# Output accumulator bank of the attention pair stage: one PSUM tile instead of two halves, with the matching PE waits on ACT's reads

A Trainium2 kernel in raw Bass, reviewed for correctness before it was run.

## The reference

~~~python
import jax, jax.numpy as jnp
from jax import lax
import numpy as np
D_MODEL = 1024
BATCH = 1
SEQ = 1024
DEPTH = 1
DEC_BATCH = 8
DEC_SEQ = 16
PAST_LEN = 512
CHUNK = 64
Q_BLOCK = 128
EPS = 1e-6
M_HEAD_DIM = 64
M_INNER = D_MODEL
M_HEADS = M_INNER // M_HEAD_DIM
M_GROUPS = 4
M_HPG = M_HEADS // M_GROUPS
M_STATE = 128
CONV_W = 4
CONV_DIM = M_INNER + 2 * M_GROUPS * M_STATE
SB_HEAD_DIM = 64
SB_HEADS = D_MODEL // SB_HEAD_DIM
SB_WIDTH = SB_HEADS * SB_HEAD_DIM
SB_SCALE = SB_HEAD_DIM ** -0.5
D_FF = -(-8 * D_MODEL // (3 * 256)) * 256
PLE_DIM = 256
OFF_Z = 0
OFF_XBC = OFF_Z + M_INNER
OFF_DT = OFF_XBC + CONV_DIM
OFF_Q = OFF_DT + M_HEADS
OFF_K = OFF_Q + SB_WIDTH
OFF_V = OFF_K + SB_WIDTH
OFF_GA = OFF_V + SB_WIDTH
OFF_GB = OFF_GA + D_MODEL
IN_COLS = OFF_GB + D_MODEL
kernel_name = "ssd_stickbreaking_gated_hybrid_step"
def rmsnorm(x, g):
    xf = x.astype(jnp.float32)
    xf = xf * lax.rsqrt(jnp.mean(xf * xf, axis=-1, keepdims=True) + EPS)
    return (xf * g.astype(jnp.float32)).astype(x.dtype)
def ssd_scan(x, dt, a_head, b_mat, c_mat, h0):
    bsz, L = x.shape[0], x.shape[1]
    q = L if L <= CHUNK else CHUNK
    nc = L // q
    x = x.reshape(bsz, nc, q, M_GROUPS, M_HPG, M_HEAD_DIM)
    dt = dt.reshape(bsz, nc, q, M_GROUPS, M_HPG)
    bm = b_mat.reshape(bsz, nc, q, M_GROUPS, M_STATE)
    cm = c_mat.reshape(bsz, nc, q, M_GROUPS, M_STATE)
    acum = jnp.cumsum(dt * a_head, axis=2)
    causal = jnp.tril(jnp.ones((q, q), dtype=bool))[None, None, :, :, None, None]
    seg = acum[:, :, :, None] - acum[:, :, None, :]
    decay = jnp.exp(jnp.where(causal, seg, -jnp.inf))
    cb = jnp.einsum('bclgn,bcsgn->bclsg', cm, bm)
    y_diag = jnp.einsum('bclsg,bclsgr,bcsgr,bcsgrp->bclgrp', cb, decay, dt, x)
    decay_end = jnp.exp(acum[:, :, -1:] - acum)
    states = jnp.einsum('bclgn,bclgr,bclgrp->bcgrpn', bm, decay_end * dt, x)
    chunk_decay = jnp.exp(acum[:, :, -1])
    def step(h, inp):
        s_c, d_c = inp
        return d_c[..., None, None] * h + s_c, h
    h_last, h_in = lax.scan(step, h0, (jnp.moveaxis(states, 1, 0), jnp.moveaxis(chunk_decay, 1, 0)))
    h_in = jnp.moveaxis(h_in, 0, 1)
    y_off = jnp.einsum('bclgn,bcgrpn,bclgr->bclgrp', cm, h_in, jnp.exp(acum))
    y = (y_diag + y_off).reshape(bsz, L, M_GROUPS, M_HPG, M_HEAD_DIM)
    return y, h_last
def sb_block(qb, qpos, k, v):
    kpos = jnp.arange(k.shape[2])
    z = jnp.einsum('bhtd,bhsd->bhts', qb, k) * SB_SCALE
    mask = (kpos[None, :] < qpos[:, None])[None, None]
    log_keep = jnp.where(mask, jax.nn.log_sigmoid(-z), 0.0)
    after = lax.cumsum(log_keep, axis=3, reverse=True) - log_keep
    w = jnp.where(mask, jnp.exp(jax.nn.log_sigmoid(z) + after), 0.0)
    return jnp.einsum('bhts,bhsd->bhtd', w, v)
def sb_attention(q, k, v, q_offset):
    bsz, nh, lq, hd = q.shape
    qpos = q_offset + jnp.arange(lq)
    if lq <= Q_BLOCK:
        return sb_block(q, qpos, k, v)
    nb = lq // Q_BLOCK
    qb = jnp.moveaxis(q.reshape(bsz, nh, nb, Q_BLOCK, hd), 2, 0)
    out = lax.map(lambda a: sb_block(a[0], a[1], k, v), (qb, qpos.reshape(nb, Q_BLOCK)))
    return jnp.moveaxis(out, 0, 2).reshape(bsz, nh, lq, hd)
def hybrid_layer(x, p, past_k, past_v, conv_hist, h0, norm_mix_g, w_in, conv_w, conv_b, dt_bias,
                 a_log, d_skip, mnorm_g, w_a, w_b, w_out, norm_ffn_g, w_gate, w_up, w_down,
                 norm_ple_g, w_ple_gate, w_ple):
    f32 = jnp.float32
    bsz, L, _ = x.shape
    h = rmsnorm(x, norm_mix_g)
    proj = h @ w_in
    z = proj[..., OFF_Z:OFF_XBC]
    xbc_raw = proj[..., OFF_XBC:OFF_DT]
    dt_raw = proj[..., OFF_DT:OFF_Q]
    q = proj[..., OFF_Q:OFF_K].reshape(bsz, L, SB_HEADS, SB_HEAD_DIM).transpose(0, 2, 1, 3)
    k = proj[..., OFF_K:OFF_V].reshape(bsz, L, SB_HEADS, SB_HEAD_DIM).transpose(0, 2, 1, 3)
    v = proj[..., OFF_V:OFF_GA].reshape(bsz, L, SB_HEADS, SB_HEAD_DIM).transpose(0, 2, 1, 3)
    gate_a = proj[..., OFF_GA:OFF_GB]
    gate_b = proj[..., OFF_GB:IN_COLS]
    xpad = jnp.concatenate([conv_hist.astype(xbc_raw.dtype), xbc_raw], axis=1)
    new_conv = xpad[:, xpad.shape[1] - (CONV_W - 1):]
    xbc = lax.conv_general_dilated(xpad, conv_w[:, None, :].astype(xpad.dtype), (1,), 'VALID',
                                   dimension_numbers=('NWC', 'WIO', 'NWC'),
                                   feature_group_count=CONV_DIM) + conv_b
    xbc = jax.nn.silu(xbc.astype(f32))
    xs = xbc[..., :M_INNER].reshape(bsz, L, M_GROUPS, M_HPG, M_HEAD_DIM)
    bm = xbc[..., M_INNER:M_INNER + M_GROUPS * M_STATE].reshape(bsz, L, M_GROUPS, M_STATE)
    cm = xbc[..., M_INNER + M_GROUPS * M_STATE:].reshape(bsz, L, M_GROUPS, M_STATE)
    dt = jax.nn.softplus(dt_raw.astype(f32) + dt_bias.astype(f32)).reshape(bsz, L, M_GROUPS, M_HPG)
    a_head = -jnp.exp(a_log.astype(f32)).reshape(M_GROUPS, M_HPG)
    h0g = h0.astype(f32).reshape(bsz, M_GROUPS, M_HPG, M_HEAD_DIM, M_STATE)
    y, h_last = ssd_scan(xs, dt, a_head, bm, cm, h0g)
    y = y + d_skip.astype(f32).reshape(M_GROUPS, M_HPG)[:, :, None] * xs
    y = (y.reshape(bsz, L, M_INNER) * jax.nn.silu(z.astype(f32))).reshape(bsz, L, M_GROUPS, M_INNER // M_GROUPS)
    y = y * lax.rsqrt(jnp.mean(y * y, axis=-1, keepdims=True) + EPS)
    y = y.reshape(bsz, L, M_INNER) * mnorm_g.astype(f32)
    branch_a = y.astype(x.dtype) @ w_a
    new_ssm = h_last.reshape(bsz, M_HEADS, M_HEAD_DIM, M_STATE)
    k_all = jnp.concatenate([past_k.astype(k.dtype), k], axis=2)
    v_all = jnp.concatenate([past_v.astype(v.dtype), v], axis=2)
    o = sb_attention(q.astype(f32), k_all.astype(f32), v_all.astype(f32), past_k.shape[2])
    o = o.transpose(0, 2, 1, 3).reshape(bsz, L, SB_WIDTH).astype(x.dtype)
    branch_b = o @ w_b
    merged = jax.nn.sigmoid(gate_a) * branch_a + jax.nn.sigmoid(gate_b) * branch_b
    x = x + merged @ w_out
    hf = rmsnorm(x, norm_ffn_g)
    x = x + (jax.nn.silu(hf @ w_gate) * (hf @ w_up)) @ w_down
    g = jax.nn.sigmoid(rmsnorm(x, norm_ple_g) @ w_ple_gate)
    x = x + g * (p.astype(x.dtype) @ w_ple)
    return x, k, v, new_conv, new_ssm
def setup_inputs(seed: int = 0) -> dict:
    key = jax.random.key(seed)
    ks = jax.random.split(key, 32)
    nrm = lambda k, s, sc: jax.random.normal(k, s, jnp.float32) * sc
    dt0 = jnp.exp(jax.random.uniform(ks[12], (DEPTH, M_HEADS), jnp.float32, np.log(1e-3), np.log(1e-1)))
    return {
        "x_prompt": nrm(ks[0], (BATCH, SEQ, D_MODEL), 1.0),
        "x_sample": nrm(ks[1], (DEC_BATCH, DEC_SEQ, D_MODEL), 1.0),
        "cache_k": nrm(ks[2], (DEPTH, DEC_BATCH, SB_HEADS, PAST_LEN, SB_HEAD_DIM), 1.0),
        "cache_v": nrm(ks[3], (DEPTH, DEC_BATCH, SB_HEADS, PAST_LEN, SB_HEAD_DIM), 1.0),
        "state_conv": nrm(ks[4], (DEPTH, DEC_BATCH, CONV_W - 1, CONV_DIM), 1.0),
        "state_ssm": nrm(ks[5], (DEPTH, DEC_BATCH, M_HEADS, M_HEAD_DIM, M_STATE), 0.1),
        "p_prompt": nrm(ks[6], (DEPTH, BATCH, SEQ, PLE_DIM), 1.0),
        "p_sample": nrm(ks[7], (DEPTH, DEC_BATCH, DEC_SEQ, PLE_DIM), 1.0),
        "norm_mix_g": 1.0 + nrm(ks[8], (DEPTH, D_MODEL), 0.02),
        "w_in": nrm(ks[9], (DEPTH, D_MODEL, IN_COLS), D_MODEL ** -0.5),
        "conv_w": nrm(ks[10], (DEPTH, CONV_W, CONV_DIM), CONV_W ** -0.5),
        "conv_b": nrm(ks[11], (DEPTH, CONV_DIM), 0.02),
        "dt_bias": dt0 + jnp.log(-jnp.expm1(-dt0)),
        "a_log": jnp.log(jax.random.uniform(ks[13], (DEPTH, M_HEADS), jnp.float32, 1.0, 16.0)),
        "d_skip": 1.0 + nrm(ks[14], (DEPTH, M_HEADS), 0.1),
        "mnorm_g": 1.0 + nrm(ks[15], (DEPTH, M_INNER), 0.02),
        "w_a": nrm(ks[16], (DEPTH, M_INNER, D_MODEL), M_INNER ** -0.5),
        "w_b": nrm(ks[17], (DEPTH, SB_WIDTH, D_MODEL), SB_WIDTH ** -0.5),
        "w_out": nrm(ks[18], (DEPTH, D_MODEL, D_MODEL), D_MODEL ** -0.5),
        "norm_ffn_g": 1.0 + nrm(ks[19], (DEPTH, D_MODEL), 0.02),
        "w_gate": nrm(ks[20], (DEPTH, D_MODEL, D_FF), D_MODEL ** -0.5),
        "w_up": nrm(ks[21], (DEPTH, D_MODEL, D_FF), D_MODEL ** -0.5),
        "w_down": nrm(ks[22], (DEPTH, D_FF, D_MODEL), D_FF ** -0.5),
        "norm_ple_g": 1.0 + nrm(ks[23], (DEPTH, D_MODEL), 0.02),
        "w_ple_gate": nrm(ks[24], (DEPTH, D_MODEL, D_MODEL), D_MODEL ** -0.5),
        "w_ple": nrm(ks[25], (DEPTH, PLE_DIM, D_MODEL), PLE_DIM ** -0.5),
        "final_norm_g": 1.0 + nrm(ks[26], (D_MODEL,), 0.02),
    }
def reference(x_prompt, x_sample, cache_k, cache_v, state_conv, state_ssm, p_prompt, p_sample,
              norm_mix_g, w_in, conv_w, conv_b, dt_bias, a_log, d_skip, mnorm_g, w_a, w_b, w_out,
              norm_ffn_g, w_gate, w_up, w_down, norm_ple_g, w_ple_gate, w_ple, final_norm_g):
    bp = x_prompt.shape[0]
    xp, xs = x_prompt, x_sample
    kp_l, vp_l, cp_l, sp_l = [], [], [], []
    ks_l, vs_l, cs_l, ss_l = [], [], [], []
    for i in range(DEPTH):
        w = (norm_mix_g[i], w_in[i], conv_w[i], conv_b[i], dt_bias[i], a_log[i], d_skip[i], mnorm_g[i],
             w_a[i], w_b[i], w_out[i], norm_ffn_g[i], w_gate[i], w_up[i], w_down[i],
             norm_ple_g[i], w_ple_gate[i], w_ple[i])
        empty_kv = jnp.zeros((bp, SB_HEADS, 0, SB_HEAD_DIM), xp.dtype)
        zero_conv = jnp.zeros((bp, CONV_W - 1, CONV_DIM), xp.dtype)
        zero_ssm = jnp.zeros((bp, M_HEADS, M_HEAD_DIM, M_STATE), jnp.float32)
        xp, kp, vp, cp, sp = hybrid_layer(xp, p_prompt[i], empty_kv, empty_kv, zero_conv, zero_ssm, *w)
        xs, k_s, v_s, c_s, s_s = hybrid_layer(xs, p_sample[i], cache_k[i], cache_v[i], state_conv[i], state_ssm[i], *w)
        kp_l.append(kp); vp_l.append(vp); cp_l.append(cp); sp_l.append(sp)
        ks_l.append(k_s); vs_l.append(v_s); cs_l.append(c_s); ss_l.append(s_s)
    y_prompt = rmsnorm(xp, final_norm_g)
    y_sample = rmsnorm(xs, final_norm_g)
    return (y_prompt, y_sample,
            jnp.stack(kp_l), jnp.stack(vp_l), jnp.stack(cp_l), jnp.stack(sp_l),
            jnp.stack(ks_l), jnp.stack(vs_l), jnp.stack(cs_l), jnp.stack(ss_l))
_drawn_inputs = setup_inputs
def setup_inputs(seed=0):
    import zlib
    import numpy as np
    out = dict(_drawn_inputs(seed))
    spreads = {}
    factors = {'mnorm_g': 5.996,
     'norm_ffn_g': 4.679,
     'norm_ple_g': 64.0,
     'final_norm_g': 7.829,
     'cache_k': 2.865}
    for name, (base, spread) in spreads.items():
        noise = np.random.default_rng([zlib.crc32(name.encode()), seed]).standard_normal(out[name].shape)
        drawn = base * np.exp(spread * noise) if base else spread * noise
        out[name] = __import__('jax').numpy.asarray(drawn.astype(out[name].dtype))
    for name, factor in factors.items():
        out[name] = (out[name] * factor).astype(out[name].dtype)
    return out
~~~

## The kernel before

This version failed with a data race:

~~~text
PsumBankConflict: PSUM bank conflict (core 0): PE WRITE(o) and the earlier Activation READ(o) both use PSUM bank 7, partitions 0-31, and nothing orders them: the earlier instruction is Activation instruction #65 and engine PE is only synchronized with Activation instructions through #64. Two engines may not access one 2048-byte PSUM bank within the same 32-partition quadrant at the same time, reads included and whether or not their bytes overlap (here partitions 0-127 on Activation and 0-63 on PE): the bank is one single-ported RAM per partition and the hardware does not arbitrate. On trn2 the NEFF runs to completion and NRT reports TRAINIUM_NC_ERROR_TYPE_PSUM_COLLISION (NRT_EXEC_COMPLETED_WITH_ERR, code 1004), a colliding read can return corrupted data and a colliding Activation or DVE write is mostly dropped; measured for every pairing of a PE write, an Activation read or write and a DVE read or write in one block, clean across quadrants and across banks. Order the two with a semaphore wait, or put them on different banks. (neuron-cc's scheduler fences such pairs, in a pass concourse does not run; Tile serializes the accesses to each PSUM bank.)
Prior Instruction I-5239 : ACT Activation wait:S[o_st]>=R[Activation_tmp_5236] out=[dt.float32@o_t_set:[[1152, 128], [1, 128]]] in=[dt.float32@o_set:[[512, 128], [1, 128]], 0, 1, 0] func=ActivationFunctionType.Copy  update:S[o_read]++1
[cut]
~~~

Parts that the change does not touch are left out, as marked.

~~~python
import numpy as np
from contextlib import ExitStack
import concourse.bass as bass
from concourse import mybir
from concourse.alu_op_type import AluOpType as ALU
F32 = mybir.dt.float32
F32R = mybir.dt.float32r
BF16 = mybir.dt.bfloat16
ACT = mybir.ActivationFunctionType
ds = bass.ds
D, SEQ, NB, TD, PAST = 1024, 1024, 8, 16, 512
EPS = 1e-6
NEG = -1e30
P = 128
KT = D // P
ROWS = SEQ + NB * TD
RT = ROWS // P
RBN = 384
NRB = ROWS // RBN
PT = SEQ // P
HD, NH, NG, HPG, NS = 64, 16, 4, 4, 128
XBC = D + 2 * NG * NS
DFF = 2816
FT = DFF // P
PLE = 256
OFF_Z = 0
OFF_XBC = OFF_Z + D
OFF_DT = OFF_XBC + XBC
OFF_Q = OFF_DT + NH
OFF_K = OFF_Q + D
OFF_V = OFF_K + D
OFF_GA = OFF_V + D
OFF_GB = OFF_GA + D
SB_SCALE = HD ** -0.5
CT = XBC // P
HEAD = 4
START, DMA_HEAD = 1, 16
V_MIX, V_CW, V_CB, V_MN, V_FFN, V_PLE, V_ALL = 0, 8, 72, 88, 96, 104, 112
# ... lines 39 to 64 left out
class WeightStream:
    def __init__(self, S):
        self.S = S
    def load(self, sp, u0, per, i, src):
        S = self.S
# ... lines 70 to 72 left out
    def split_hi(self, act, u0, per, i, last_block):
        S = self.S
# ... lines 75 to 77 left out
    def split_lo(self, dve, u0, per, i, last_block):
        S = self.S
# ... lines 80 to 111 left out
def stage_prologue(nc, S, A, first_tiles):
    with ExitStack() as ctx:
        def sb(name, shape, dt=F32):
            return ctx.enter_context(nc.sbuf_tensor(name, shape, dt))
# ... lines 116 to 124 left out
        pt = [ctx.enter_context(nc.psum_tensor(f"x_t{n}", [P, KT, P], F32)) for n in range(3)]
        pv = ctx.enter_context(nc.psum_tensor("vec_t", [P, V_ALL], F32))
# ... lines 127 to 132 left out
        with nc.Block() as block:
# ... lines 134 to 193 left out
            def _(act):
# ... lines 195 to 197 left out
                act.nop().then_inc(S.gg_done, HEAD)
                act.nop().then_inc(S.o_read, HEAD)
                def square(r):
                    act.wait_ge(x_in[r], 16)
# ... lines 202 to 287 left out
DU = double_units()
ND = len(DU)
# ... lines 290 to 295 left out
UNITS = [u for d in range(ND) for u in units_of(d)]
NU = len(UNITS)
LAG = 3
STEPS = ND + LAG
SLOTS = 2 * STEPS
S_AT = [d for d in range(ND) if DU[d][0] == "s"]
U_OLD = [2 * d + 1 for d in S_AT]
CACHE_AT = {0: 0, 1: 1, 2: 2, 3: 3, 8: 4, 9: 5, 10: 6, 11: 7}
TURN_AT = {d + LAG + 1: j for j, d in enumerate(S_AT)}
O_BANKS = [("p", t) for t in range(5)] + [("s", 0), ("p", 5), ("p", 6), ("s", 1), ("p", 7)]
NO = len(O_BANKS)
def o_bank(d):
    return O_BANKS.index(DU[d][:2])
def left_of(u):
# ... lines 310 to 323 left out
FILL = {False: fill_slots(12), True: fill_slots(6)}
# ... lines 325 to 331 left out
BLOCKS_AT = {last: block_steps(last) for last in (False, True)}
# ... lines 333 to 335 left out
        for m in range(6):
            out[block_slot(False, m) + 1].append(("kv"[m // 3], m % 3))
    return out
ROWS_AT = {last: rows_slots(last) for last in (False, True)}
def tp_events(last):
    ev = []
    for s in range(STEPS):
        if s in CACHE_AT:
            ev.append(("cache", CACHE_AT[s]))
        if s in TURN_AT:
            ev.append(("o", TURN_AT[s]))
        ev += ROWS_AT[last][2 * s]
        ev += ROWS_AT[last][2 * s + 1]
        if 0 <= s - 1 < ND:
            ev += [("w", 2 * s - 2), ("w", 2 * s - 1)]
    return ev
KV = [(x, rb) for x in "kv" for rb in range(3)]
TP = {last: tp_events(last) for last in (False, True)}
NTP = len(TP[False])
TP_PAIRS = len(KV) + NTP * (NH // 2 - 1) + len(TP[True])
STAGE_OF = (1, 0, 1, 0, 1, 0, None, None, None, 0, 1, 0)
class Turn:
    def __init__(self, i, par, last=False):
        self.i, self.par, self.last = i, par, last
    def tp(self, ev):
        return HEAD + len(KV) + NTP * self.i + TP[self.last].index(ev) + 1
    def bank_free(self, ev):
        return self.tp(ev) - (3 if TP[self.last].index(ev) >= 2 else 2)
    def unit(self, u):
        return HEAD + NU * self.i + u + 1
def stage_pairs(nc, S, A, b0, u0, tiles, next_tiles):
    N = NH // 2
    assert NTP % 3 == 2 and NO % 2 == 0 and NU % 4 == 0 and N % 2 == 0, (NTP, NO, NU)
    with ExitStack() as ctx:
        def sb(name, shape, dt=F32):
            return ctx.enter_context(nc.sbuf_tensor(name, shape, dt))
        sem = S.sem
        q_hi, q_lo = sb("q_hi", [P, ROWS], F32R), sb("q_lo", [P, ROWS], F32R)
        k_hi = [sb(f"k_hi{n}", [P, ROWS], F32R) for n in range(2)]
        k_lo = [sb(f"k_lo{n}", [P, ROWS], F32R) for n in range(2)]
        k_new = [sb(f"k_new{n}", [P, P]) for n in range(2)]
        q_diag = sb("q_diag", [P, NB, 2, TD])
        stage = [sb(f"qkv_stage{n}", [P, RBN]) for n in range(2)]
        kv_out = [sb(f"kv_out{n}", [P, 3, P]) for n in range(2)]
        v_rows = S.v_rows
        keep = [sb(f"keep{n}", [P, 512]) for n in range(2)]
        wgt = [sb(f"wgt{n}", [P, 512]) for n in range(4)]
        left = [sb(f"left{n}", [P, SEQ + 1]) for n in range(2)]
        w_t = [sb(f"w_t{n}", [P, 4, P]) for n in range(4)]
        kc = sb("k_cache", [P, 4, 4, 2, HD])
        vc = sb("v_cache", [P, 4, 2, 4, HD])
        kc_t = sb("k_cache_t", [P, 4, PAST])
        o_t = sb("o_t", [P, ROWS])
        o_s = sb("o_sample", [P, P])
        gate = [sb(f"gate{n}", [P, RBN]) for n in range(2)]
        def bank(name):
            return ctx.enter_context(nc.psum_tensor(name, [P, 512], F32))
        acc = [bank("acc0"), bank("acc1")]
        zb = [bank("z0"), bank("z1")]
        tp = [bank("tp0"), bank("tp1"), bank("tp2")]
        both = bank("o")
        ob = [both[:, n * P:(n + 1) * P] for n in range(2)]
        kc_in, vc_in, o_stored = sem("kc_in"), sem("vc_in"), sem("o_st")
        kv_stored = [sem(f"kv_st{n}") for n in range(2)]
        gate_stored = [sem(f"gt_st{n}") for n in range(3)]
        new_done, packed, zeroed, v_turned = sem("new_done"), sem("packed"), sem("zeroed"), sem("v_turned")
        k_out = A.new_k_prompt[0, 0], A.new_k_sample[0]
        v_out = A.new_v_prompt[0, 0], A.new_v_sample[0]
        PRE_BLOCKS, PRE_TILES = 9, 3
        def b_end(i, m):
            return HEAD + b0 + PRE_BLOCKS + 12 * i + m + 1
        def pre_end(m):
            return HEAD + b0 + m + 1
        def pre_tp(ev):
            return HEAD + KV.index(ev) + 1
        def turns(fori):
            with fori(0, N // 2 - 1) as q:
                for par in range(2):
                    yield Turn(2 * q + par, par)
            yield Turn(N - 2, 0)
            yield Turn(N - 1, 1, True)
        per_m = [3, 3, 2 + NB] * 2
        KV0 = 16 * sum(per_m[m] for m in range(6) if m % 2 == 0)
        KV1 = 16 * sum(per_m[m] for m in range(6) if m % 2 == 1)
        def kv_before(p, m):
            return (KV1 if m % 2 else KV0) * p + 16 * sum(per_m[n] for n in range(m) if n % 2 == m % 2)
        with nc.Block() as block:
            @block.sync
            def _(sp):
                for s in (o_stored, *kv_stored, *gate_stored):
                    sp.nop().then_inc(s, DMA_HEAD)
                def cache_k(i, j, free):
                    if free is not None:
                        sp.wait_ge(S.tp_done, free)
                    for n in range(4):
                        for s in range(4):
                            src = A.cache_k[0, 4 * j + n, ds(2 * i, 2)].rearrange("h (s p) d -> s p h d", s=4)[s]
                            sp.dma_start(kc[:, n, s, :, :], src).then_inc(kc_in, 16)
                def cache_v(t, j):
                    sp.wait_ge(S.av_done, t.unit(U_OLD[0]) if j else HEAD + NU * t.i)
                    for n in range(4):
                        sp.dma_start(vc[:, n, :, :, :].rearrange("p h s d -> p h (s d)"),
                                     A.cache_v[0, 4 * j + n, ds(2 * t.i, 2)].rearrange("h (p s) d -> p h (s d)", s=4))\
                          .then_inc(vc_in, 16)
                def store_rows(p, m, drained):
                    sp.wait_ge(S.tp_drained, drained)
                    src = kv_out[m % 2]
                    prompt, sample = (k_out, v_out)[m // 3]
                    n = 3 if m % 3 < 2 else 2
                    for r in range(n):
                        s0 = (m % 3) * RBN + r * P
                        sp.dma_start(prompt[ds(2 * p, 2), s0:s0 + P, :].rearrange("h p d -> p h d"),
                                     src[:, r, :].rearrange("p (h d) -> p h d", h=2)).then_inc(kv_stored[m % 2], 16)
                    if n == 2:
                        for b in range(NB):
                            sp.dma_start(sample[b, ds(2 * p, 2)].rearrange("h p d -> p h d"),
                                         src[TD * b:TD * (b + 1), 2, :].rearrange("p (h d) -> p h d", h=2))\
                              .then_inc(kv_stored[m % 2], 16)
                def store_gate(t, rb):
                    sp.wait_ge(S.acc_read_a, b_end(t.i, (0 if t.last else 6) + rb))
                    sp.dma_start(S.d_gate_a[ds(t.i, 1), :, rb * RBN:(rb + 1) * RBN].rearrange("a p n -> (a p) n"),
                                 gate[rb % 2][:, :]).then_inc(gate_stored[rb], 16)
# ... lines 458 to 471 left out
                for t in turns(sp.Fori):
# ... lines 473 to 488 left out
                    sp.wait_ge(S.tp_drained, t.tp(("o", 1)))
                    sp.wait_ge(S.o_read, HEAD + NO * (t.i + 1))
                    sp.dma_start(S.d_o[ds(t.i, 1)].rearrange("a p n -> (a p) n"), o_t[:, :]).then_inc(o_stored, 16)
                for s, n in ((kv_stored[0], KV0), (kv_stored[1], KV1), (o_stored, 16), *((g, 16) for g in gate_stored)):
                    sp.wait_ge(s, DMA_HEAD + N * n)
            @block.tensor
            def _(pe):
# ... lines 496 to 516 left out
                    out = tp[m % 2 if n is None else n % 3]
                    for r in range(3):
                        last = pe.transpose(out[:, r * P:(r + 1) * P], src[:, r * P:(r + 1) * P], S.ident[:, :])
                    last.then_inc(S.tp_done, 1)
                def rows_of(t, slot):
                    for ev in ROWS_AT[t.last][slot]:
                        turn_rows(ev, TP[t.last].index(ev), b_end(t.i, KV.index(ev)), t.bank_free(ev))
                def open_tp(t, ev):
                    pe.wait_ge(S.tp_drained, t.bank_free(ev))
                    return tp[TP[t.last].index(ev) % 3]
                def cache_t(t, b):
                    pe.wait_ge(kc_in, 512 * t.i + 256 * (b // 4 + 1))
                    out = open_tp(t, ("cache", b))
                    for s in range(4):
                        last = pe.transpose(out[:, s * P:(s + 1) * P], kc[:, b % 4, s, :, :].rearrange("p h d -> p (h d)"), S.ident[:, :])
                    last.then_inc(S.tp_done, 1)
                def scores(t, d):
                    pe.wait_ge(S.gg_done, HEAD + NU * t.i + 2 * d)
                    if DU[d][0] == "p":
                        _, r, s0, n, first, final = DU[d]
                        if first and r % 3 == 0:
                            pe.wait_ge(packed, 6 * t.i + 3 + r // 3 + 1)
                        cut = s0 + n > r * P
                        for m, (q, k) in enumerate(((q_hi, k_hi), (q_lo, k_hi), (q_hi, k_lo))):
                            for h in range(2):
                                half = slice(64 * h, 64 * h + 64)
                                last = pe.matmul(zb[h][:, 0:n], q[half, r * P:(r + 1) * P], k[t.par][half, s0:s0 + n],
                                                 start=(m == 0), stop=(m == 2 and not cut))
                                if m == 2 and not cut:
                                    last.then_inc(S.z_done, 1)
                        if cut:
                            for h in range(2):
                                pe.matmul(zb[h][:, n - P:n], S.ident_b[:, :], S.mask_p[:, :], start=False, stop=True)\
                                  .then_inc(S.z_done, 1)
                        return
                    j = DU[d][1]
                    if j == 0:
                        pe.wait_ge(new_done, 3 * t.i + 3)
                    q = q_diag[:, 4 * j:4 * j + 4, :, :].rearrange("p b h t -> p (b h t)")
                    pe.matmul(zb[0][:, 0:P], q, k_new[t.par][:, :], start=True, stop=False)
                    pe.matmul(zb[0][:, 0:P], S.ident_b[:, :], S.mask_s[j][:, :], start=False, stop=True).then_inc(S.z_done, 1)
                    pe.wait_ge(S.tp_drained, t.tp(("cache", 4 * j + 3)))
                    for b in range(4):
                        last = pe.matmul(zb[1][32 * b:32 * b + 32, :],
                                         q_diag[:, 4 * j + b, :, :].rearrange("p h t -> p (h t)"),
                                         kc_t[:, b, :], start=True, stop=True)
                    last.then_inc(S.z_done, 1)
                def transposes(t, d):
                    for u in (2 * d, 2 * d + 1):
                        kind, n = UNITS[u][0], UNITS[u][4]
                        pe.wait_ge(S.pw_done, t.unit(u))
                        out = open_tp(t, ("w", u))
                        w = wgt[u % 4]
                        for c in range(n // P):
                            src = w[:, c:PAST:4] if kind == "old" else w[:, c * P:(c + 1) * P]
                            last = pe.transpose(out[:, c * P:(c + 1) * P], src, S.ident[:, :])
                        last.then_inc(S.tp_done, 1)
                def values(t, d):
                    u = 2 * d
                    pe.wait_ge(S.tp_drained, t.tp(("w", u + 1)))
                    o = ob[o_bank(d) % 2]
                    w0, w1 = w_t[u % 4], w_t[u % 4 + 1]
                    if DU[d][0] == "p":
                        _, r, s0, n, first, final = DU[d]
                        if first:
                            pe.wait_ge(S.o_read, HEAD + NO * t.i + o_bank(d) - 1)
                        for c in range(n // P):
                            for h, w in enumerate((w0, w1)):
                                last = pe.matmul(o[64 * h:64 * h + 64, 0:P],
                                                 v_rows[t.par][:, s0 // P + c, 64 * h:64 * h + 64], w[:, c, :],
                                                 start=(first and c == 0), stop=(final and c == n // P - 1))
                                if c == n // P - 1:
                                    last.then_inc(S.av_done, 1)
                        return
                    pe.wait_ge(S.o_read, HEAD + NO * t.i + o_bank(d) - 1)
                    pe.matmul(o[:, 0:P], w0[:, 0, :], v_rows[t.par][:, PT, :], start=True, stop=False).then_inc(S.av_done, 1)
                    pe.wait_ge(vc_in, 128 * t.i + 64 * (DU[d][1] + 1))
                    for c in range(4):
                        for b in range(4):
                            last = pe.matmul(o[32 * b:32 * b + 32, 0:P], w1[:, c, 32 * b:32 * b + 32],
                                             vc[:, b, :, c, :], start=False, stop=(c == 3))
                    last.then_inc(S.av_done, 1)
                def turn_o(t, j):
                    pe.wait_ge(S.o_read, HEAD + NO * t.i + O_BANKS.index(("s", j)) + 1)
                    out = open_tp(t, ("o", j))
                    pe.transpose(out[:, 0:P], o_s[:, :], S.ident[:, :]).then_inc(S.tp_done, 1)
                def pre_rows(m):
                    ev = KV[m]
                    turn_rows(ev, None, pre_end(m), HEAD + m - 1)
                for m in range(PRE_BLOCKS):
                    pe.wait_ge(S.lo_done, HEAD + u0 + m // 3 + 1)
                    pe.wait_ge(S.acc_read_a, HEAD + b0 + m - 1)
                    product(b0 + m, m // 3, m, 0, KT)
                    if 1 <= m <= 6:
                        pre_rows(m - 1)
                for t in turns(pe.Fori):
                    for s in range(STEPS):
                        if s < ND:
                            scores(t, s)
                        if 0 <= s - LAG < ND:
                            values(t, s - LAG)
                        if s in CACHE_AT:
                            cache_t(t, CACHE_AT[s])
                        if s in TURN_AT:
                            turn_o(t, TURN_AT[s])
                        fill(t, 2 * s)
                        rows_of(t, 2 * s)
                        fill(t, 2 * s + 1)
                        rows_of(t, 2 * s + 1)
                        if 0 <= s - 1 < ND:
                            transposes(t, s - 1)
            @block.scalar
            def _(act):
                def evict_qk(src, buf, kind, rb, par):
                    cols = slice(rb * RBN, (rb + 1) * RBN)
                    act.activation((q_hi if kind == "q" else k_hi[par])[:, cols], src, ACT.Copy)
                    if rb == 2 and kind == "k":
                        act.activation(k_new[par][:, :], src[:, 2 * P:3 * P], ACT.Copy).then_inc(new_done, 1)
                    if rb == 2 and kind == "q":
                        act.wait_ge(zeroed, 1)
                        for h in range(2):
                            half = slice(64 * h, 64 * h + 64)
                            act.activation(q_diag[half, :, h, :], src[half, 2 * P:3 * P].rearrange("p (b t) -> p b t", t=TD),
                                           ACT.Copy).then_inc(new_done, 1)
                    act.activation(buf[:, :], src, ACT.Copy).then_inc(S.acc_read_a, 1)
                def pre_block(m):
                    act.wait_ge(S.acc_done, pre_end(m))
                    src, buf = acc[(b0 + m) % 2][:, 0:RBN], stage[m % 2]
                    if 2 <= m < 8:
                        act.wait_ge(S.tp_done, pre_tp(KV[m - 2]))
                        act.wait_ge(packed, min(m - 1, 3))
                    if m == 8:
                        act.wait_ge(packed, 4)
                    if m // 3 == 1:
                        act.activation(buf[:, :], src, ACT.Copy).then_inc(S.acc_read_a, 1)
                    else:
                        evict_qk(src, buf, "q" if m >= 6 else "k", m % 3, 0)
                def copy_block(t, m):
                    act.wait_ge(S.acc_done, b_end(t.i, m))
                    src = acc[(b0 + PRE_BLOCKS + m) % 2][:, 0:RBN]
                    kind, rb, n = "kvgq"[m // 3], m % 3, 6 * (t.i + 1)
                    if kind == "g":
                        if rb == 2:
                            act.wait_ge(gate_stored[0], DMA_HEAD + 16 * t.i + 16)
                        else:
                            act.wait_ge(gate_stored[rb], DMA_HEAD + 16 * t.i)
                            if rb == 0:
                                act.wait_ge(gate_stored[2], DMA_HEAD + 16 * t.i)
                        act.activation(gate[rb % 2][:, :], src, ACT.Sigmoid).then_inc(S.acc_read_a, 1)
                        return
                    buf = stage[STAGE_OF[m]]
                    if m < 2:
                        act.wait_ge(packed, n - 1 + m)
                    elif m < 6:
                        act.wait_ge(packed, n + min(m - 1, 3))
                        act.wait_ge(S.tp_done, t.tp(KV[m - 2]))
                    elif m < 11:
                        act.wait_ge(S.tp_done, t.tp(("v", 2)))
                    else:
                        act.wait_ge(packed, n + 4)
                    if kind == "v":
                        act.activation(buf[:, :], src, ACT.Copy).then_inc(S.acc_read_a, 1)
                    else:
                        evict_qk(src, buf, kind, rb, 1 - t.par)
                def last_block(t, m):
                    if m < 3:
                        copy_block_gate(t, m)
                        return
                    act.wait_ge(S.acc_done, b_end(t.i, m))
                    rb = m % 3
                    act.activation(S.dt_t[:, rb * RBN:(rb + 1) * RBN], acc[(b0 + PRE_BLOCKS + m) % 2][:, 0:RBN], ACT.Copy)\
                       .then_inc(S.acc_read_a, 1)
                def copy_block_gate(t, rb):
                    act.wait_ge(S.acc_done, b_end(t.i, rb))
                    if rb == 2:
                        act.wait_ge(gate_stored[0], DMA_HEAD + 16 * t.i + 16)
                    else:
                        act.wait_ge(gate_stored[rb], DMA_HEAD + 16 * t.i)
                        if rb == 0:
                            act.wait_ge(gate_stored[2], DMA_HEAD + 16 * t.i)
                    act.activation(gate[rb % 2][:, :], acc[(b0 + PRE_BLOCKS + rb) % 2][:, 0:RBN], ACT.Sigmoid)\
                       .then_inc(S.acc_read_a, 1)
                def sigmoids(t, u):
                    n = UNITS[u][4]
                    act.wait_ge(S.z_done, t.unit(u))
                    act.wait_ge(S.p_done, t.unit(u) - 2)
                    act.activation(keep[u % 2][:, 0:n], zb[u % 2][:, 0:n], ACT.Sigmoid, scale=-SB_SCALE)\
                       .then_inc(S.kk_done, 1)
                    if u >= 4:
                        act.wait_ge(S.tp_done, t.tp(("w", u - 4)))
                    act.activation(wgt[u % 4][:, 0:n], zb[u % 2][:, 0:n], ACT.Sigmoid, scale=SB_SCALE)\
                       .then_inc(S.gg_done, 1)
                def read_o(t, d):
                    act.wait_ge(S.av_done, t.unit(2 * d + 1))
                    if o_bank(d) == 0:
                        act.wait_ge(o_stored, DMA_HEAD + 16 * t.i)
                    kind, r = DU[d][:2]
                    src = ob[o_bank(d) % 2]
                    if kind == "p":
                        act.activation(o_t[:, r * P:(r + 1) * P], src[:, 0:P], ACT.Copy).then_inc(S.o_read, 1)
                    else:
                        if r == 1:
                            act.wait_ge(S.tp_done, t.tp(("o", 0)))
                        act.activation(o_s[:, :], src[:, 0:P], ACT.Copy).then_inc(S.o_read, 1)
                for m in range(PRE_BLOCKS):
                    pre_block(m)
                    if m % 3 == 2:
                        S.W.split_hi(act, u0 + 2 + m // 3, 4, 0, pre_end(m))
                for t in turns(act.Fori):
                    for s in range(STEPS):
                        if s < ND:
                            sigmoids(t, 2 * s)
                            sigmoids(t, 2 * s + 1)
                        if 0 <= s - LAG < ND and (DU[s - LAG][0] == "s" or DU[s - LAG][5]):
                            read_o(t, s - LAG)
                        for m in BLOCKS_AT[t.last][s]:
                            if t.last:
                                last_block(t, m)
                            else:
                                copy_block(t, m)
                            if m % 3 == 2:
                                S.W.split_hi(act, u0 + PRE_TILES + 2 + m // 3, 4, t.i, b_end(t.i, m))
            @block.vector
            def _(dve):
                def low(buf, kind, rb, par, staged):
                    cols = slice(rb * RBN, (rb + 1) * RBN)
                    dve.wait_ge(S.acc_read_a, staged)
                    hi, lo = (q_hi, q_lo) if kind == "q" else (k_hi[par], k_lo[par])
                    dve.tensor_tensor(lo[:, cols], buf[:, :], hi[:, cols].bitcast(F32), ALU.subtract).then_inc(packed, 1)
                def drain_rows(p, par, ev, src, done):
                    kind, x = ev
                    m = KV.index(ev)
                    dve.wait_ge(S.tp_done, done)
                    dve.wait_ge(kv_stored[m % 2], DMA_HEAD + kv_before(p, m))
                    rows = src[:, 0:RBN].rearrange("p (r c) -> p r c", c=P)
                    if kind == "v":
                        dve.tensor_copy(v_rows[par][:, 3 * x:3 * x + 3, :], rows).then_inc(v_turned, 1)
                        dve.wait_ge(v_turned, 3 * p + x + 1)
                        dve.tensor_copy(kv_out[m % 2][:, :, :], v_rows[par][:, 3 * x:3 * x + 3, :])\
                           .then_inc(S.tp_drained, 1)
                    else:
                        dve.tensor_copy(kv_out[m % 2][:, :, :], rows).then_inc(S.tp_drained, 1)
                def drain(t, ev):
                    src = tp[TP[t.last].index(ev) % 3]
                    kind, x = ev
                    if kind in "kv":
                        drain_rows(t.i + 1, 1 - t.par, ev, src, t.tp(ev))
                        return
                    dve.wait_ge(S.tp_done, t.tp(ev))
                    if kind == "cache":
                        dve.wait_ge(S.z_done, t.unit(U_OLD[0]) if x >= 4 else HEAD + NU * t.i)
                        dve.tensor_copy(kc_t[:, x % 4, :], src[:, :]).then_inc(S.tp_drained, 1)
                    elif kind == "w":
                        dve.wait_ge(S.av_done, t.unit(x) - 4)
                        c = UNITS[x][4] // P
                        dve.tensor_copy(w_t[x % 4][:, 0:c, :], src[:, 0:c * P].rearrange("p (c m) -> p c m", c=c))\
                           .then_inc(S.tp_drained, 1)
                    else:
# ... lines 775 to 837 left out
def stage_steps(nc, S, A):
    with ExitStack() as ctx:
        def sb(name, shape, dt=F32):
            return ctx.enter_context(nc.sbuf_tensor(name, shape, dt))
        def bank(name):
            return ctx.enter_context(nc.psum_tensor(name, [P, 512], F32))
# ... lines 844 to 847 left out
        rate = sb("rate", [P, NH])
        tb, sums, ends, batch = bank("dt_rows"), bank("sums"), bank("ends"), bank("batch_ends")
        act_s, dve_s, pe_s = sem("dt_act"), sem("dt_dve"), sem("dt_pe")
        def over_tiles(v):
# ... lines 852 to 908 left out
SSD_TP = ["hist", "tail", ("rows", 0)]
# ... lines 910 to 912 left out
SSD_ORDER = (2, 3, 0, 1)
SILU_AT = (6, 8, 10, 12)
NTP2 = len(SSD_TP)
PAD = 3
XW = PAD + SEQ
XP_COLS = XW + NB * (PAD + TD)
def stage_ssd(nc, S, A, b0, ba0, u0, t0, tiles, next_tiles):
    BPI, PER = 24, 8
    HC = HPG * HD
    with ExitStack() as ctx:
        def sb(name, shape, dt=F32):
            return ctx.enter_context(nc.sbuf_tensor(name, shape, dt))
        def bank(name):
            return ctx.enter_context(nc.psum_tensor(name, [P, 512], F32))
# ... lines 927 to 952 left out
        y = sb("conv_out", [P, 4, ROWS])
        acc = [bank("sacc0"), bank("sacc1")]
        tp = [bank("stp0"), bank("stp1")]
        al, cbb, stb, yy = bank("decay_rows"), bank("cb"), bank("states"), bank("ys")
        hist_clear, hist_in, h0_in = sem("hist_clear"), sem("hist_in"), sem("h0_in")
        tail_st, state_st, h0_st, gb_st, y_st = sem("tail_st"), sem("state_st"), sem("h0_st"), sem("gb_st"), sem("y_st")
# ... lines 959 to 975 left out
        with nc.Block() as block:
# ... lines 977 to 1042 left out
            def _(pe):
# ... lines 1044 to 1131 left out
                HEAD_BLOCKS = 9
# ... lines 1133 to 1444 left out
def tools(nc, S, ctx, tag):
    def sb(name, shape, dt=F32):
        return ctx.enter_context(nc.sbuf_tensor(f"{tag}_{name}", shape, dt))
    def bank(name):
        return ctx.enter_context(nc.psum_tensor(f"{tag}_{name}", [P, 512], F32))
    def sem(name):
        return S.sem(f"{tag}_{name}")
    return sb, bank, sem
def tile_of(t, k):
    return t[ds(k, 1)].rearrange("a p n -> (a p) n")
# ... lines 1455 to 1468 left out
def stage_attention_out(nc, S, A, b0, bv0, u0, tiles, next_tiles):
    with ExitStack() as ctx:
        sb, bank, sem = tools(nc, S, ctx, "a")
        src_t = [S.stream[:, n, 0:ROWS] for n in range(2)]
        gate = [sb(f"gate{n}", [P, ROWS]) for n in range(2)]
        out = [S.stream[:, 2 + n, 0:ROWS] for n in range(2)]
        first_src = src_t + out
        acc = [bank(f"acc{n}") for n in range(6)]
        src_in = S.o_in
        gate_in = [sem("gate_in0"), sem("gate_in1")]
# ... lines 1479 to 1561 left out
def stage_merge(nc, S, A, b0, bv0, u0, tiles, next_tiles):
    with ExitStack() as ctx:
        sb, bank, sem = tools(nc, S, ctx, "b")
        gate = [S.stream[:, n, 0:ROWS] for n in range(2)]
        part = [S.stream[:, 2 + n, 0:ROWS] for n in range(2)]
        prod = [sb(f"prod{n}", [P, RBN]) for n in range(2)]
        acc = [bank(f"acc{n}") for n in range(6)]
        gate_in = [sem("gate_in0"), sem("gate_in1")]
        hi_done, sum_done, lo_done = sem("hi"), sem("sum"), sem("lo")
# ... lines 1571 to 1625 left out
def stage_out(nc, S, A, b0, bv0, u0, tiles, next_tiles):
    with ExitStack() as ctx:
        sb, bank, sem = tools(nc, S, ctx, "c")
        xr = [S.stream[:, n, 0:ROWS].rearrange("p (r c) -> p r c", c=P) for n in range(2)]
        xs = [S.stream[:, 2 + n, 0:ROWS] for n in range(2)]
        sq = [sb(f"sq{n}", [P, RBN]) for n in range(2)]
        gcol = sb("gcol", [P, 2])
        acc = [bank("acc0"), bank("acc1")]
        x_in, stored = [sem("x_in0"), sem("x_in1")], [sem("st0"), sem("st1")]
        S.x_stored = stored
# ... lines 1636 to 1722 left out
def stage_ffn(nc, S, A, b0, bv0, u0, next_tiles):
    N = FT // 2
    with ExitStack() as ctx:
        sb, bank, sem = tools(nc, S, ctx, "f")
        x = S.x_t
        rstd = sb("rstd", [P, ROWS])
# ... lines 1729 to 1732 left out
        squares = gs + sg
        acc = [bank(f"acc{n}") for n in range(6)]
        ssum = bank("ssum")
        x_in = sem("x_in")
        sum_done, var_done, root_done = sem("sum"), sem("var"), sem("root")
# ... lines 1738 to 1749 left out
        with nc.Block() as block:
# ... lines 1751 to 1868 left out
            def _(dve):
# ... lines 1870 to 1921 left out
                LAG = 3
# ... lines 1923 to 1965 left out
F_PASS = 12
F_FIRST = 3 + F_PASS
def ple_tile(A, d, j):
    return wsrc(A.w_ple_gate[0] if j == 0 else A.w_ple[0], d * P)
def stage_ple(nc, S, A, b0, bv0, u0):
    with ExitStack() as ctx:
        sb, bank, sem = tools(nc, S, ctx, "p")
        x = S.x_t
        rstd = sb("rstd", [P, ROWS])
# ... lines 1975 to 1977 left out
        pe_t = [sb(f"emb{n}", [P, RBN]) for n in range(3)]
        acc = [bank(f"acc{n}") for n in range(6)]
        tp = [bank(f"tp{n}") for n in range(2)]
        p_in, sum_done, var_done, root_done = sem("p_in"), sem("sum"), sem("var"), sem("root")
        pt_done, phi_done, plo_done = sem("pt"), sem("phi"), sem("plo")
        sg_done, rec_done, mul_done = sem("sg"), sem("rec"), sem("mul")
        N = KT
# ... lines 1985 to 2072 left out
def stage_final(nc, S, A):
    with ExitStack() as ctx:
        sb, bank, sem = tools(nc, S, ctx, "end")
        gain = sb("gain", [P, D])
        junk = sb("squares", [P, D])
        var, root, rstd = sb("var", [P, RT]), sb("root", [P, RT]), sb("rstd", [P, RT])
        out = [sb(f"out{n}", [P, D]) for n in range(3)]
        pt = [ctx.enter_context(nc.psum_tensor(f"y_t{n}", [P, D], F32)) for n in range(4)]
# ... lines 2081 to 2130 left out
SSD_STEPS = 54
def hybrid_step(nc, A):
    S = Store()
    with ExitStack() as ctx:
        def sb(name, shape, dt=F32):
            return ctx.enter_context(nc.sbuf_tensor(name, shape, dt))
        def sem(name):
            return ctx.enter_context(nc.semaphore(name))
        S.sem = sem
        S.W = WeightStream(S)
        def dram(name):
            return nc.dram_tensor(name, (KT, P, ROWS), F32).ap()
# ... lines 2143 to 2146 left out
        S.z_done, S.tp_done, S.av_done = sem("z_done"), sem("tp_done"), sem("av_done")
        S.kk_done, S.gg_done, S.o_read = sem("keep_done"), sem("grab_done"), sem("o_read")
        S.tp_drained, S.p_done, S.pw_done = sem("tp_drained"), sem("left_done"), sem("weights_done")
        S.dve_steps = Steps(sem("dve_steps"))
# ... lines 2151 to 2178 left out
        with ExitStack() as tmp:
            S.tmp = tmp.enter_context(nc.sbuf_tensor("mask_tmp", [P, P], F32))
# ... lines 2181 to 2183 left out
        with ExitStack() as pairs:
            S.v_rows = [pairs.enter_context(nc.sbuf_tensor(f"v_rows{n}", [P, RT, P], F32)) for n in range(2)]
# ... lines 2186 to 2190 left out
        S.stream = ctx.enter_context(nc.sbuf_tensor("stream", [P, 4, XP_COLS], F32))
        stage_ssd(nc, S, A, b, ba, u, t0, ssd_tiles, four(b_t))
        u, b = u + 8 * NG, b + 8 * NRB * NG
        S.ss = ctx.enter_context(nc.sbuf_tensor("sq_sums", [P, ROWS], F32))
        with ExitStack() as two:
            S.R1_hi = two.enter_context(nc.sbuf_tensor("operand1_hi", [P, KT, ROWS], F32R))
            S.R1_lo = two.enter_context(nc.sbuf_tensor("operand1_lo", [P, KT, ROWS], F32R))
# ... lines 2198 to 2202 left out
        with ExitStack() as late:
            S.x_t = late.enter_context(nc.sbuf_tensor("x_t", [P, KT, ROWS], F32))
# ... lines 2205 to 2208 left out
_INS = ["x_prompt", "x_sample", "cache_k", "cache_v", "state_conv", "state_ssm", "p_prompt", "p_sample",
        "norm_mix_g", "w_in", "conv_w", "conv_b", "dt_bias", "a_log", "d_skip", "mnorm_g", "w_a", "w_b", "w_out",
        "norm_ffn_g", "w_gate", "w_up", "w_down", "norm_ple_g", "w_ple_gate", "w_ple", "final_norm_g"]
_OUTS = [((1, SEQ, D), "y_prompt"), ((NB, TD, D), "y_sample"),
# ... lines 2213 to 2216 left out
def kernel(**inputs):
# ... lines 2218 to 2223 left out
    for name in _INS:
        a = _np.ascontiguousarray(inputs[name])
        arrays[f"in_{name}"] = a
        A.__dict__[name] = nc.dram_tensor(f"in_{name}", a.shape, _mybir.dt.from_np(a.dtype), kind="ExternalInput").ap()
    for shape, name in _OUTS:
        A.__dict__[name] = nc.dram_tensor(f"out_{name}", shape, _mybir.dt.float32, kind="ExternalOutput").ap()
# ... lines 2230 to 2233 left out
~~~

## The change

The attention value products previously alternated between two 128-column halves of one PSUM bank, so PE could write one half while ACT was still reading the other. The change makes the whole bank a single accumulator, `ob = bank("o")`. PE now opens a new accumulation only after ACT has read every earlier one, by waiting for `o_read` at `HEAD + NO * t.i + o_bank(d)`. The eight-bank budget of the stage stays as it was.

~~~diff
--- before.py
+++ after.py
@@ -392,10 +392,9 @@
             return ctx.enter_context(nc.psum_tensor(name, [P, 512], F32))
         acc = [bank("acc0"), bank("acc1")]
         zb = [bank("z0"), bank("z1")]
         tp = [bank("tp0"), bank("tp1"), bank("tp2")]
-        both = bank("o")
-        ob = [both[:, n * P:(n + 1) * P] for n in range(2)]
+        ob = bank("o")
         kc_in, vc_in, o_stored = sem("kc_in"), sem("vc_in"), sem("o_st")
         kv_stored = [sem(f"kv_st{n}") for n in range(2)]
         gate_stored = [sem(f"gt_st{n}") for n in range(3)]
         new_done, packed, zeroed, v_turned = sem("new_done"), sem("packed"), sem("zeroed"), sem("v_turned")
@@ -573,23 +572,23 @@
                         last.then_inc(S.tp_done, 1)
                 def values(t, d):
                     u = 2 * d
                     pe.wait_ge(S.tp_drained, t.tp(("w", u + 1)))
-                    o = ob[o_bank(d) % 2]
+                    o = ob
                     w0, w1 = w_t[u % 4], w_t[u % 4 + 1]
                     if DU[d][0] == "p":
                         _, r, s0, n, first, final = DU[d]
                         if first:
-                            pe.wait_ge(S.o_read, HEAD + NO * t.i + o_bank(d) - 1)
+                            pe.wait_ge(S.o_read, HEAD + NO * t.i + o_bank(d))
                         for c in range(n // P):
                             for h, w in enumerate((w0, w1)):
                                 last = pe.matmul(o[64 * h:64 * h + 64, 0:P],
                                                  v_rows[t.par][:, s0 // P + c, 64 * h:64 * h + 64], w[:, c, :],
                                                  start=(first and c == 0), stop=(final and c == n // P - 1))
                                 if c == n // P - 1:
                                     last.then_inc(S.av_done, 1)
                         return
-                    pe.wait_ge(S.o_read, HEAD + NO * t.i + o_bank(d) - 1)
+                    pe.wait_ge(S.o_read, HEAD + NO * t.i + o_bank(d))
                     pe.matmul(o[:, 0:P], w0[:, 0, :], v_rows[t.par][:, PT, :], start=True, stop=False).then_inc(S.av_done, 1)
                     pe.wait_ge(vc_in, 128 * t.i + 64 * (DU[d][1] + 1))
                     for c in range(4):
                         for b in range(4):
@@ -710,9 +709,9 @@
                     act.wait_ge(S.av_done, t.unit(2 * d + 1))
                     if o_bank(d) == 0:
                         act.wait_ge(o_stored, DMA_HEAD + 16 * t.i)
                     kind, r = DU[d][:2]
-                    src = ob[o_bank(d) % 2]
+                    src = ob
                     if kind == "p":
                         act.activation(o_t[:, r * P:(r + 1) * P], src[:, 0:P], ACT.Copy).then_inc(S.o_read, 1)
                     else:
                         if r == 1:
~~~

## The check

The check is the build for the chip, then a run in the instruction-level simulator with its race detector on. The run must end, and the outputs must be finite and agree with the reference within bounds. The ways it can end:

A. it passes
B. a data race: two accesses to the same memory (SBUF, PSUM or DRAM) that nothing orders, a PSUM bank conflict among them
C. a semaphore race: a wait that different increments can meet, or an increment or clear that is not ordered with a wait and can change what the wait sees
D. deadlock or hang: instructions wait on each other for ever, whether the build finds the cycle, the simulator stops, or the run times out
E. NaN or inf turns up in an output or on the way
F. wrong values: finite, but they differ from the reference by more than the check allows
G. a read of memory that was never written or still holds another tile's data, or an access out of bounds
H. the build refuses the kernel: no space, an operand or instruction that the hardware rules do not allow, or a check of the builder such as low-precision accumulation
I. the chip stops the program with an error

## The review, before the run

**The reported conflict.** ACT reads `ob` in `read_o`; PE writes it in `values`. `o_read` starts at HEAD and gains one per read, so `HEAD + NO * t.i + o_bank(d)` covers every read listed earlier in `O_BANKS`. In the other direction, `act.wait_ge(S.av_done, t.unit(2 * d + 1))` covers both increments of unit pair d. The Trainium skill's PSUM page forbids two engines on one bank and quadrant at once, and this pair is now ordered. For p0 to p4 the wait is met: at step s PE needs the `read_o` of ACT step s-1, which follows sigmoids that `scores` already waits for.

**Order of units against `O_BANKS`: the least trusted place.** The new wait is safe only if units open the bank in `O_BANKS` order, one at a time. `double_units()` is not shown, but the constants pin it down.
- Units hold at most 512 columns. Row tile r needs (r+1)*128, so p0 to p3 take one unit each and p4 to p7 take two. With two sample units, ND = 14, NU = 28, NTP = 8+2+6+28 = 44. The assertion `NTP % 3 == 2` holds.
- STEPS = 17. `TURN_AT` uses d + LAG + 1, which must be at most 16, so the second sample unit has d ≤ 12.
- Its `scores` waits for `t.tp(("cache", 7))`. `CACHE_AT` puts cache 7 at step 11, where PE calls `cache_t` after `scores`. So d ≥ 12.
- Hence s1 is at 12, leaving only d = 13 after it. p7 has two units and closes after s1, so its first unit comes before s1.
- The same pattern fits the first sample unit. Caches 4 to 7 start at step 8, just after an s0 at 7. That gives p4 at 4 and 5, p5a at 6, s0 at 7, p5b at 8.

So sample units sit inside open prompt groups, which the two halves allowed: p5 has index 6 (half 0) and s0 index 5 (half 1).

**What the new wait does.** At step 9 PE runs `values(t, 6)`, the first unit of p5. It waits for `o_read` ≥ HEAD + 6. Only p0 to p4 have been read, so the value is HEAD + 5. The sixth read is s0's, which needs `values(t, 7)`, later in PE's own stream. PE stops; ACT soon stops on `z_done` or `av_done`, and DVE and SP follow. The old `- 1` asked for HEAD + 5 and passed.

If p5 is instead contiguous, p7 around s1 gives the same cycle: p7a waits for HEAD + 9 with 8 reads made. If s1 were at 11, PE would wait in `scores` for its own later `cache_t`. Every placement consistent with these lines stops PE in the first trip.

Relaxing the wait would not repair it. s0's `start=True` writes the same columns as the open p5 sum. Even in separate halves, the PSUM page says such a start clears the written bits across the bank in its quadrants, so p5b would overwrite instead of add.

**Checked and found safe.**
- `zb`: `scores` waits for `gg_done` through pair d-1, after both sigmoid reads.
- `tp`: `bank_free` subtracts 2 for indices 0 and 1, matching previous-trip indices 42 and 43 on banks 0 and 1.
- `acc`: the shown pre-block wait `b0 + m - 1` frees the block two back.
- `w_t`: the drain waits for `av_done` at `unit(x) - 4`; `wgt` waits for the transpose of u-4; `keep` waits for `p_done` of u-2.
- `o_t`: bank 0's read waits for `o_stored` of the previous trip.
- `o_s`: the second sample read waits for `tp_done` of `("o", 0)`.
- Shapes: `ob` is [128, 512], and writes and reads use columns 0:128.
- Bank count: 2 + 2 + 3 + 1 = 8.

**Remaining risk.** The earlier run stopped at an early o read, consistent with about step 4, so an unseen race between there and step 9 could be reported first.

Chances: A 4%, B 8%, C 2%, D 79%, E 1%, F 4%, G 1%, H 1%, I 0%.

Forecast: D

## The result

The version deadlocked.

~~~text
DeadlockException: Deadlock detected!
simulate(): machine quiescent with 40 timeline(s) still parked — deadlock:
  core 0 I-16657: parked on SemWait { wait: SyncWait { sync_type: semaphore, id: 101, ant_name: Some("acc_read_a"), wait_mode: sem_ge_reg, wait_value: None, wait_reg: Some("SP_tmp_737") }, receive_overhead_ns: 0 }
  core 0 I-2376: parked on DeviceAcquire { device: Engine { engine: PE, component: WAIT_STAGE }, role: OTHER, parts: DeviceParts { mask: 65535, mode: 0 } }
  core 0 I-2376: parked on SemWait { wait: SyncWait { sync_type: semaphore, id: 113, ant_name: Some("tp_drained"), wait_mode: sem_ge_reg, wait_value: None, wait_reg: Some("PE_tmp_2373") }, receive_overhead_ns: 29 }
  core 0 I-2377: parked on DeviceAcquire { device: Engine { engine: PE, component: WAIT_STAGE }, role: OTHER, parts: DeviceParts { mask: 65535, mode: 0 } }
  core 0 I-2378: parked on DeviceAcquire { device: Engine { engine: PE, component: WAIT_STAGE }, role: OTHER, parts: DeviceParts { mask: 65535, mode: 0 } }
  core 0 I-2379: parked on DeviceAcquire { device: Engine { engine: PE, component: WAIT_STAGE }, role: OTHER, parts: DeviceParts { mask: 65535, mode: 0 } }
  core 0 I-2381: parked on DeviceAcquire { device: Engine { engine: PE, component: WAIT_STAGE }, role: OTHER, parts: DeviceParts { mask: 65535, mode: 0 } }
  core 0 I-2382: parked on DeviceAcquire { device: Engine { engine: PE, component: WAIT_STAGE }, role: OTHER, parts: DeviceParts { mask: 65535, mode: 0 } }
  core 0 I-2383: parked on DeviceAcquire { device: Engine { engine: PE, component: WAIT_STAGE }, role: OTHER, parts: DeviceParts { mask: 65535, mode: 0 } }
  core 0 I-2384: parked on DeviceAcquire { device: Engine { engine: PE, component: WAIT_STAGE }, role: OTHER, parts: DeviceParts { mask: 65535, mode: 0 } }
  core 0 I-2385: parked on DeviceAcquire { device: Engine { engine: PE, component: ISSUE_QUEUE }, role: OTHER, parts: DeviceParts { mask: 65535, mode: 0 } }
  core 0 I-5442: parked on SemWait { wait: SyncWait { sync_type: semaphore, id: 107, ant_name: Some("z_done"), wait_mode: sem_ge_reg, wait_value: None, wait_reg: Some("Activation_tmp_5439") }, receive_overhead_ns: 4 }
  core 0 I-6758: parked on SemWait { wait: SyncWait { sync_type: semaphore, id: 108, ant_name: Some("tp_done"), wait_mode: sem_ge_reg, wait_value: None, wait_reg: Some("DVE_tmp_6755") }, receive_overhead_ns: 11 }
  core 0 I-7892: parked on SemWait { wait: SyncWait { sync_type: semaphore, id: 111, ant_name: Some("grab_done"), wait_mode: sem_ge_reg, wait_value: None, wait_reg: Some("Pool_tmp_7889") }, receive_overhead_ns: 8 }
[cut]
~~~

## The repair

A later version passed the same check. Against the failing version:

~~~diff
--- before.py
+++ after.py
@@ -294,19 +294,19 @@
     _, t, s0, n, first, final = DU[d]
     return [("p", t, h, s0, n, first, final) for h in range(2)]
 UNITS = [u for d in range(ND) for u in units_of(d)]
 NU = len(UNITS)
 LAG = 3
 STEPS = ND + LAG
 SLOTS = 2 * STEPS
 S_AT = [d for d in range(ND) if DU[d][0] == "s"]
 U_OLD = [2 * d + 1 for d in S_AT]
-CACHE_AT = {0: 0, 1: 1, 2: 2, 3: 3, 8: 4, 9: 5, 10: 6, 11: 7}
+CACHE_AT = {0: 0, 1: 1, 2: 2, 3: 3, 7: 4, 8: 5, 9: 6, 10: 7}
 TURN_AT = {d + LAG + 1: j for j, d in enumerate(S_AT)}
 O_BANKS = [("p", t) for t in range(5)] + [("s", 0), ("p", 5), ("p", 6), ("s", 1), ("p", 7)]
 NO = len(O_BANKS)
 def o_bank(d):
     return O_BANKS.index(DU[d][:2])
 def left_of(u):
     return UNITS[u][2]
 def before_on_left(u):
     return max((m for m in range(u) if left_of(m) == left_of(u)), default=None)
~~~

## Why

The fault is the schedule of the cache transposes, `CACHE_AT = {0: 0, 1: 1, 2: 2, 3: 3, 8: 4, 9: 5, 10: 6, 11: 7}`, against a wait in `scores`. For a sample unit, `scores` runs `pe.wait_ge(S.tp_drained, t.tp(("cache", 4 * j + 3)))`. For the second sample unit (j = 1) this is the drain of cache 7.

Where that unit sits follows from `O_BANKS` and the sizes, if each group's unit pairs stand together in that order; the repaired run, which passes with the same `o_read` waits, requires that they do. The score bank and the `keep` and `wgt` tiles of a prompt unit hold at most 512 columns, so p0 to p3 take one unit pair each and p4 to p7 take two. In the order p0 to p4, s0, p5, p6, s1, p7 this gives:

| Group | d |
|---|---|
| p0 to p3 | 0 to 3 |
| p4 | 4, 5 |
| s0 | 6 |
| p5 | 7, 8 |
| p6 | 9, 10 |
| s1 | 11 |
| p7 | 12, 13 |

Then ND = 14, and the event count is 8 + 2 + 6 + 28 = 44, which satisfies `NTP % 3 == 2`.

PE's order inside step 11 is `scores(t, 11)`, then `values(t, 8)`, then `cache_t(t, 7)`. The waiter comes first. `scores` issues the first half of s1 and then stops on `tp_drained` until cache 7 is drained. DVE can drain cache 7 only after `tp_done` from `cache_t(t, 7)`, and that call stands later in PE's own stream. PE therefore waits for itself through DVE, and this holds in every trip that has s1, the first included.

The tool's lines match.
- PE is parked on `tp_drained`, not on `o_read`, and DVE on `tp_done`.
- ACT is parked on `z_done`. The first half of s1 has incremented `z_done`, so ACT can finish unit 22 and then wait for unit 23.
- Pool on `grab_done` fits as a consequence, though its code is among the omitted lines. SP on `acc_read_a` fits because ACT's later block copies never run.

The changed lines are not the cause. `CACHE_AT` stands in the earlier version too; that run stopped at the PSUM bank conflict before this point could be reported. With the order above, the new `o_read` wait can be met. At step 10, `values(t, 7)` opens p5 and needs HEAD + 6. That is p0 to p4 and s0, whose values run at step 9 and which ACT reads after them.

The repair moves caches 4 to 7 to steps 7 to 10. Cache 7 is then transposed at step 10, before `scores(t, 11)`. `kc_t` is still safe, because the drain of cache 4 waits for `z_done` of `U_OLD[0]`, and s0's scores are issued at step 6. This is a cure. It does not touch `ob`, the `o_read` waits or any semaphore, and the repaired version passes with them as they are.

Not settled: the registers' values are not printed, so neither the trip nor the awaited event is read off directly, and `double_units()` is not shown. The placement d = 11 is also what the runs require. At 12 or later, the old schedule would already have met this wait; at 10 or earlier, the repaired one would still stop.

## On a chip

It would hang on a chip as well: PE's in-order program would wait for a drain that depends on its own later transpose, and that count can never arrive. This rests on the code; the Trainium skill's "Debugging Trainium Hangs" page names unsatisfiable semaphore waits as a cause of hangs. Not run on a chip.

## The review in hindsight

The letter was right, but the main mechanism was wrong. The step that failed is "So d ≥ 12", followed by "Hence s1 is at 12". It took the `scores` wait on cache 7 as satisfiable and derived the unit order from that, although this wait was itself the thing to test.

The printed `O_BANKS` puts p7 after s1, and the review had already counted two units for p7 and 14 in all. With p7's two kept together, that places s1 at 11. The review wrote the true fault as a side remark: "If s1 were at 11, PE would wait in `scores` for its own later `cache_t`."

From the forced order it then built sample units inside open prompt groups and a stall on `o_read`. The tool shows PE on `tp_drained`, and the repaired version passes with the same `o_read` waits. So no group is opened inside another, and the warning about `start=True` clearing an open p5 sum does not apply here, though the PSUM rule behind it stands. "Every placement consistent with these lines stops PE in the first trip" is not refuted: for s1 at 11 it rests on the `scores` wait, which is the real stop.

## What to carry to other kernels

When a step schedule drives several in-order engines, place every wait in its engine's own stream and check that the work it needs, through the other engines, stands earlier there. Derive the positions from the sizes and order lists, never from the assumption that a wait can be met. A run that stops early at a race says nothing about later waits, so a change that removes the race can expose an older deadlock in lines it never touched.
